# A change to a kernel

A Trainium2 kernel in raw Bass. Each change is traced through the code before it is run; then its result is given, and at the end why.

## The inputs

From the reference program:

~~~python
D_MODEL = 1024
BATCH = 1
SEQ = 512
DEPTH = 2
GRID_W = 64
CTX_LEN = 256
HEAD_DIM = 64
D_CONV = 512
CONV_K = 31
NA_HEADS = 8
NA_MAX_ROWS = 8
NA_COLS = 16
WA_HEADS = 8
WA_KV_HEADS = 2
WA_WINDOW = 128
WA_BLOCK = 128
ROPE_BASE = 10000.0
EPS = 1e-6
D_NA = NA_HEADS * HEAD_DIM
D_WA = WA_HEADS * HEAD_DIM
D_WA_KV = WA_KV_HEADS * HEAD_DIM
SPLIT_SIZES = (2 * D_CONV, D_CONV, D_NA, D_NA, D_NA, D_NA, D_WA, D_WA_KV, D_WA_KV, D_WA, 3 * D_MODEL)
D_IN = sum(SPLIT_SIZES)
SPLIT_POINTS = tuple(int(v) for v in np.cumsum(SPLIT_SIZES)[:-1])
SPLIT_STARTS = (0,) + SPLIT_POINTS
N_MIXERS = 2
LRU_WIDTH = 1280
LRU_BLOCKS = 10
LRU_BLOCK_W = LRU_WIDTH // LRU_BLOCKS
LRU_CONV = 4
LRU_C = 8.0
N_HEADS = 16
N_KV = 4
GROUP = N_HEADS // N_KV
N_BRANCH = 3
CMP_BLOCK = 32
CMP_STRIDE = 16
CMP_HIDDEN = 256
SEL_BLOCK = 64
N_SELECT = 8
WINDOW = 512
Q_BLOCK = 64
FORCED_BONUS = 1e4
NEG = -1e30
Q_COLS = N_HEADS * HEAD_DIM
KV_COLS = 2 * N_KV * HEAD_DIM
D_FF = 3072
FFN_CONV = 3
def setup_inputs(seed=0):
    out = dict(first_inputs(seed))
    for name, value in second_inputs(seed + 1).items():
        if name != "x":
            out[name + "_2"] = value
    return out
def setup_inputs(seed=0):
    import zlib
    import numpy as np
    out = dict(_drawn_inputs(seed))
    spreads = {}
    factors = {'norm_g': 8.0,
     'b_ada': 3.615,
     'conv_b': 8.0,
     'cln_g': 8.0,
     'cln_b': 8.0,
     'na_q_norm': 8.0,
     'na_k_norm': 8.0,
     'na_rpb': 8.0,
     'wa_q_norm': 8.0,
     'wa_k_norm': 8.0,
     'wa_sink': 8.0,
     'lru_gate_b_2': 180.096,
     'nsa_cmp_b1_2': 64.0,
     'ffn_conv_b_2': 30.648,
     'lru_norm_g_2': 64.0,
     'lru_conv_b_2': 64.0,
     'lru_gate_w_2': 47.424,
     'lru_a_param_2': 62.04,
     'nsa_norm_g_2': 8.0,
     'nsa_w_in_2': 3.337,
     'nsa_cmp_pos_2': 8.0,
     'nsa_cmp_w1_2': 5.437,
     'nsa_cmp_w2_2': 4.496,
     'nsa_w_out_2': 3.132,
     'ffn_norm_g_2': 8.0,
     'lru_w_in_2': 8.0,
     'lru_conv_w_2': 8.0,
     'lru_w_out_2': 8.0}
    for name, (base, spread) in spreads.items():
        noise = np.random.default_rng([zlib.crc32(name.encode()), seed]).standard_normal(out[name].shape)
        drawn = base * np.exp(spread * noise) if base else spread * noise
        out[name] = jnp.asarray(drawn.astype(out[name].dtype))
    for name, factor in factors.items():
        out[name] = (out[name] * factor).astype(out[name].dtype)
    return out
~~~

## The kernel

This version passes the check below. Parts that the changes do not touch are left out, as marked.

~~~python
import itertools
import math
from contextlib import ExitStack
import numpy as np
import concourse.bass as bass
from concourse import mybir
F32 = mybir.dt.float32
F32R = mybir.dt.float32r
ALU = mybir.AluOpType
ACT = mybir.ActivationFunctionType
AX = mybir.AxisListType
S = 512
NCTX = 256
NT = S + NCTX
EPS = 1e-6
NEG = -1e30
# ... lines 17 to 23 stand in the diff
                 (f"cln_g{_l}", 4), (f"cln_b{_l}", 4), (f"na_q{_l}", 1), (f"na_k{_l}", 1),
                 (f"wa_q{_l}", 1), (f"wa_k{_l}", 1), (f"sink{_l}", 8)]
SM_PARTS += [("lru_norm", 8), ("lru_conv_w", 40), ("lru_conv_b", 10), ("gate_b", 20), ("a_param", 10),
# ... lines 27 to 34 left out
SM_N = _n
# ... lines 36 to 44 left out
class Events:
# ... lines 46 to 48 left out
    def begin(self):
# ... lines 50 to 57 left out
    def did(self, name, *keys, by=1):
        n = self.count[name] = self.count.get(name, 0) + by
        self.latest[name.split("_")[0]] = (name, n)
        for k in keys:
            self.at.setdefault(k, []).append((name, n))
        return self.sem(name), by
    def here(self, who, key):
        if who in self.latest:
            self.at.setdefault(key, []).append(self.latest[who])
    def due(self, who, *keys):
        need, seen = {}, self.seen.setdefault(who, {})
        for k in listed(keys):
            for name, n in (self.known[k] if self.known is not None else ()):
                if n > seen.get(name, 0):
                    need[name] = seen[name] = n
        return [(self.sem(name), n) for name, n in sorted(need.items())]
# ... lines 74 to 77 left out
        self.slot, self.after = {}, {}
    def take(self, name):
        i = self.idle.pop(0)
        self.slot[name], self.after[name] = i, self.free[i]
    def release(self, name, *keys):
        i = self.slot[name]
        assert i not in self.idle
        self.idle.append(i)
        self.free[i] = list(keys)
    def of(self, name):
        return self.slots[self.slot[name]]
# ... lines 89 to 98 left out
        self.banks, self.free, self.held, self.after = banks, free, {}, {}
    def take(self, name, which):
        self.held[name] = which
        self.after[name] = listed([self.free[i] for i in which])
        for i in which:
            self.free[i] = None
    def release(self, name, *keys):
        for i in self.held[name]:
            self.free[i] = list(keys)
    def of(self, name):
        return self.banks[self.held[name][0]]
class Inert:
    def then_inc(self, sem, by): return self
    def wait_ge(self, sem, n): return self
    def matmul(self, *a, **k): return self
    def transpose(self, *a, **k): return self
    def activation(self, *a, **k): return self
    def preload_act_table_set(self, *a): return self
    def tensor_copy(self, *a, **k): return self
    def tensor_tensor(self, *a, **k): return self
    def tensor_scalar(self, *a, **k): return self
    def scalar_tensor_tensor(self, *a, **k): return self
# ... lines 121 to 125 left out
    def dma_start(self, *a, **k): return self
# ... lines 127 to 133 left out
R768 = [(0, 512, 0), (512, 256, 512)]
# ... lines 135 to 158 left out
class Plan:
    def __init__(self, PS, STAT, T, U):
        self.pairs, self.stat = Ring(PS), Ring(STAT)
        self.tmp = self.T_ring = Ring(T)
        self.W, self.wj, self.parts = [], {}, {}
        self.steps, self.sub = {}, {}
        self.orders, self.banks, self.pts = {}, {}, {}
        self.ticks = 0
        self.begin()
        for L in range(2):
            self.mix(L)
        self.tmp = Ring(U)
        sq = self.lru()
        sq = self.ffn(0, sq)
        sq = self.nsa(sq)
        sq = self.ffn(1, sq)
# ... lines 175 to 178 left out
    def chunk(self, name, part, args):
        self.wj[name, part] = len(self.W)
        self.W.append(args)
# ... lines 182 to 186 left out
    def squares(self, sq):
        self.pairs.take(("sq", sq))
    def square(self, sq, k):
        self.tmp.take(("sqt", sq, k))
        self.tmp.release(("sqt", sq, k), ("sqm", sq, k))
# ... lines 192 to 198 left out
    def root(self, sq, ntok):
        self.rsqrt(("root", sq), ("sq", sq))
    def rms(self, sq):
        for k in range(8):
            self.tmp.take(("h", sq, k))
# ... lines 204 to 210 stand in the diff
        self.pairs.take(("modt", L, c))
        self.tmp.release(("row", L, c), ("modt", L, c))
        self.pairs.release(("modt", L, c), ("modv", L, c))
    def tick(self, n):
        for _ in range(n):
            if self.ticks < 32:
                c, k = divmod(self.ticks, 8)
                if k == 0:
                    self.pairs.take(("mod", 1, c))
# ... lines 220 to 242 stand in the diff
        self.squares(("o", L))
        for m in range(8):
            nm = ("wo", L, m)
            self.linear(nm, [((f"w_o{L}", m, 0, 1024, 1), list(range(8)))])
            self.pairs.release(nm, ("x1", L, m))
# ... lines 248 to 258 left out
    def branch(self, L, br):
# ... lines 260 to 277 left out
        def tops(p, f):
            return [("max", L, br, p, f, j) for j in range(len(maxima(L, br)))]
        def rows(p, f):
            return [("tr", L, br, p, f, half) for half in range(2 if L == 0 else 1)]
        def used(p, f, among, after, pin):
            out = []
            for i in range(nst + 1):
                if i < nst:
                    out.append(("st", L, br, p, f, i))
                if i == 1 and br:
                    out.append(("es", L, br, p, f))
                if i:
                    out.append(("pv", L, br, p, f, i - 1))
                if i == after and among:
                    out.append(pin)
                if i >= after:
                    out += among[i - after:i - after + 1]
            return out + among[nst + 1 - after:] + ([("sink", L, br, p, f)] if br else []) + [("fin", L, br, p, f)]
        def heads(p):
            if p < 0:
                return []
            a, b = [None] * HOLDS[L][0], [None] * HOLDS[L][1]
# ... lines 300 to 306 stand in the diff
            held = min(1.0, 0.6 * (last - first) / max(hold, 1))
            when, t, n = {}, first, len(steps)
            for i, u in enumerate(extra):
# ... lines 310 to 399 left out
    def attn(self, L, br):
# ... lines 401 to 405 left out
        B = self.banks[L, br] = Banks([p2[:, 0:512], p2[:, 512:1024], p3[:, 0:512], p3[:, 512:1024]],
                                      [lent.free[0], lent.free[0], lent.free[1], lent.free[1]])
        pt = self.pts[L, br] = Ring([0, 1])
        turn, tmp, pairs = 0, self.tmp, self.pairs
        for u in order:
# ... lines 411 to 471 left out
            elif kind == "max":
                B.take(u, (2 + turn % 2,))
                B.release(u, ("mx",) + u[1:])
                turn += 1
# ... lines 476 to 481 stand in the diff
                B.take(u, (2 + (turn % 2),))
                turn += 1
                pt.take(u)
                B.release(u, ("ex",) + u[1:])
# ... lines 486 to 524 left out
        nm = ("rx", m)
# ... lines 526 to 544 left out
        sq = ("o", 1)
# ... lines 546 to 558 left out
    def nsa(self, sq):
        self.root_held(sq)
        turn = list(self.pairs.idle)
# ... lines 562 to 564 left out
        self.bank, self.mbank = Ring(banks[0:5], free[0:5]), Ring(banks[5:8], free[5:8])
# ... lines 566 to 575 left out
        bank, tmp = self.bank, self.tmp
# ... lines 577 to 590 left out
        elif u[0] in ("vt", "gt"):
# ... lines 592 to 726 left out
def build(nc, t, out):
    ctx = ExitStack()
    def sb(name, shape, dt=F32, stack=ctx):
        return stack.enter_context(nc.sbuf_tensor(name, shape, dt))
    with ctx:
        X = sb("X", [128, 8, S])
        RAW = [sb(f"RAW{i}", [128, 1024]) for i in range(NRAW)]
        WH = [sb(f"WH{i}", [128, 1024], F32R) for i in range(NSPL)]
        WL = [sb(f"WL{i}", [128, 1024], F32R) for i in range(NSPL)]
        CO = sb("CO", [128, 512])
        MODS = [sb(f"MOD{i}", [128, 24, 2]) for i in range(2)]
        AB = sb("AB", [128, 8, 2])
        EPSC = sb("EPSC", [128, 1])
        STAT = sb("STAT", [128, 8, 8])
        PS = ctx.enter_context(nc.psum_tensor("PS", [128, 4, 1024], F32))
        CS = sb("CS", [128, 16])
        C4 = sb("C4", [128, 8, 4], F32R)
        both = ExitStack()
        T = [sb(f"T{i}", [128, NT], F32, both) for i in range(6)]
# ... lines 746 to 755 stand in the diff
        for L in range(2):
            with ExitStack() as lay:
                ntk = NTK[L]
                HH[L] = sb(f"Hh{L}", [128, 8, NT], F32R, lay)
                HL[L] = sb(f"Hl{L}", [128, 8, NT], F32R, lay)
# ... lines 761 to 786 left out
                more = [("ID", [128, 128], F32R), ("MK", [128, 256], F32R), ("Ea", [128, 512], F32)]
# ... lines 788 to 842 left out
        ident, ones, bones, rmat = (CO[:, 128 * i:128 * i + 128] for i in range(4))
        sems = ExitStack()
        E = Events(lambda name: sems.enter_context(nc.semaphore("s_" + name)))
        did, due, here = E.did, E.due, E.here
        P = Plan([PS[:, i, :] for i in range(4)], [STAT[:, i, :] for i in range(8)], T, U)
        pairs, stat = P.pairs, P.stat
        def smc(a, b):
            return SMA[:, a:b] if a < SM_1 else SM[:, a - SM_1:b - SM_1]
        def sm(name, a=0, n=None):
            o, w = SM_AT[name]
            return smc(o + a, o + a + (w - a if n is None else n))
        def xa(k, a0, n):
            return X[:, k, a0:a0 + n] if a0 < S else XC2[:, k, a0 - S:a0 - S + n]
        def buf(name):
            return (P.T_ring if name in P.T_ring.slot else P.tmp).of(name)
        def was(name):
            return (P.T_ring if name in P.T_ring.slot else P.tmp).after[name]
        RANGES = {"in": R768, ("o", 0): R768, ("o", 1): R512, "lru": R512, ("f", 0): R512, "nsa": R512, ("f", 1): R512}
        done = {"act": 0, "dve": 0, "pool": 0, "sync": 0}
        rounded = [j for j, w in enumerate(P.W) if w[4]]
        half = {j: i % NSPL for i, j in enumerate(rounded)}
        earlier = {j: ("wfree", rounded[i - NSPL]) if i >= NSPL else None for i, j in enumerate(rounded)}
        def sp_loads(sp, upto):
            while done["sync"] <= min(upto, len(P.W) - 1):
                j = done["sync"]
                name, i, c0, n, _ = P.W[j]
                for w in due("sync", ("wlo", j - NRAW) if j >= NRAW else None):
                    sp.wait_ge(*w)
                sp.dma_start(RAW[j % NRAW][:, 0:n], t[name][i, :, c0:c0 + n]).then_inc(*did(f"q_w{j % NRAW}", ("raw", j), by=16))
                done["sync"] += 1
        def act_split(act, upto):
            while done["act"] <= min(upto, len(P.W) - 1):
                j = done["act"]
                n, how = P.W[j][3:5]
                if how:
                    for w in due("act", ("raw", j), earlier[j]):
                        act.wait_ge(*w)
                    act.activation(WH[half[j]][:, 0:n], RAW[j % NRAW][:, 0:n], ACT.Copy).then_inc(*did("act_whi", ("whi", j)))
                done["act"] += 1
        def dve_split(dve, upto):
            while done["dve"] <= min(upto, len(P.W) - 1):
                j = done["dve"]
                n, how = P.W[j][3:5]
                if how == 1:
                    for w in due("dve", ("whi", j)):
                        dve.wait_ge(*w)
                    dve.tensor_tensor(WL[half[j]][:, 0:n], RAW[j % NRAW][:, 0:n], WH[half[j]][:, 0:n].bitcast(F32), ALU.subtract).then_inc(*did("dve_wlo", ("wlo", j)))
                done["dve"] += 1
# ... lines 891 to 898 left out
        def pe_linear(pe, name, rhs, ranges, need, sq=None):
# ... lines 900 to 921 left out
        def act_square(act, sq, k, need):
            b = buf(("sqt", sq, k))
            for a0, n, c in RANGES[sq]:
                for w in due("act", need, was(("sqt", sq, k))):
                    act.wait_ge(*w)
                act.activation(b[:, a0:a0 + n], xa(k, a0, n), ACT.Square).then_inc(*did("act_sq", ("sqx", sq, k)))
        def pe_square(pe, sq, k):
            ps, b = pairs.of(("sq", sq)), buf(("sqt", sq, k))
            for a0, n, c in RANGES[sq]:
                for w in due("pe", ("sqx", sq, k), pairs.after["sq", sq], ("co",)):
                    pe.wait_ge(*w)
                pe.matmul(ps[:, c:c + n], ones, b[:, a0:a0 + n], start=(k == 0), stop=(k == 7)).then_inc(*did("pe_sq", ("sqm", sq, k)))
        def root_in(rs):
            return RI if rs in KEPT else buf((rs, "y"))
        def act_rsqrt(act, rs, n, load=True):
            y, v = root_in(rs), buf((rs, "v"))
            hs = [slice(0, n // 2), slice(n // 2, n)]
            if load:
                act.preload_act_table_set("natural_log_exp_and_others")
            for i, h in enumerate(hs):
                for w in due("act", (rs, "d", i), KEPT[rs] if rs in KEPT else was((rs, "y"))):
                    act.wait_ge(*w)
                act.activation(y[:, h], v[:, h], ACT.Ln).then_inc(*did("act_rs", (rs, "ln", i)))
            for i, h in enumerate(hs):
                for w in due("act", (rs, "ln", i)):
                    act.wait_ge(*w)
                act.activation(y[:, h], y[:, h], ACT.Exp, scale=-0.5).then_inc(*did("act_rs", (rs, "exp", i)))
        def dve_rsqrt(dve, rs, ps, n, scale, need):
            y, v, a = root_in(rs), buf((rs, "v")), buf((rs, "a"))
            hs = [slice(0, n // 2), slice(n // 2, n)]
            for i, h in enumerate(hs):
                for w in due("dve", need, was((rs, "v"))):
                    dve.wait_ge(*w)
                dve.tensor_scalar(v[:, h], ps[:, h], scale, EPS, ALU.mult, ALU.add).then_inc(*did("dve_rs", (rs, "d", i), (rs, "read")))
            for i, h in enumerate(hs):
                for w in due("dve", (rs, "exp", i), was((rs, "a"))):
                    dve.wait_ge(*w)
                dve.scalar_tensor_tensor(a[:, h], y[:, h], -0.5, y[:, h], ALU.mult, ALU.mult).then_inc(*did("dve_rs", (rs, "1", i)))
            for i, h in enumerate(hs):
                for w in due("dve", (rs, "1", i)):
                    dve.wait_ge(*w)
                dve.tensor_tensor(a[:, h], a[:, h], v[:, h], ALU.mult).then_inc(*did("dve_rs", (rs, "2", i)))
            for i, h in enumerate(hs):
# ... lines 965 to 972 stand in the diff
                    bi, lo, hi = bias_of(k, q), hl[:, k, a0:a0 + n], hh[:, k, a0:a0 + n].bitcast(F32)
                    for w in due("dve", ("hh", sq, k, q)):
                        dve.wait_ge(*w)
                    if bi is None:
                        dve.tensor_tensor(lo, h[:, a0:a0 + n], hi, ALU.subtract).then_inc(*did("dve_h", ("hl", sq, k)))
                    else:
# ... lines 979 to 1033 stand in the diff
                pe.wait_ge(*w)
            for m in range(6):
                mm = pe.transpose(ps[:, 4 * m:4 * m + 4], row[0:4, 128 * m:128 * m + 128], ident[0:4, 0:4])
            mm.then_inc(*did("pe_modt", ("modt", L, c)))
        def act_mod_end(act, L, c):
            for w in due("act", ("mm", L, c, 7), was(("row", L, c))):
                act.wait_ge(*w)
            act.activation(buf(("row", L, c))[0:4, 0:NT], pairs.of(("mod", L, c))[0:4, 0:NT], ACT.Copy).then_inc(*did("act_row", ("row", L, c)))
        def dve_mod_end(dve, L, c):
            p3 = pairs.of(("modt", L, c))[:, 0:24].rearrange("p (m q) -> p m q", m=6)
            dst = MODS[L][:, 6 * c:6 * c + 6, :]
            for w in due("dve", ("modt", L, c), ("sm",)):
                dve.wait_ge(*w)
            dve.tensor_tensor(dst, p3[:, :, 0:2], sm(f"b_ada{L}", 6 * c, 6).unsqueeze(2).broadcast_to([128, 6, 2]), ALU.add).then_inc(*did("dve_mod", ("modb", L, c)))
            for w in due("dve", ("modb", L, c)):
                dve.wait_ge(*w)
            dve.tensor_tensor(dst, dst, p3[:, :, 2:4], ALU.add).then_inc(*did("dve_mod", ("modv", L, c), ("mods", L)))
        cs3 = CS[:, :].rearrange("p (k q) -> p k q", k=8)
        def act_begin(act):
            for i in range(6):
                src = t["x"][128 * i:128 * i + 128, :] if i < 4 else t["ctx"][128 * (i - 4):128 * (i - 4) + 128, :]
                act.dma_start(XT[i][:, :], src).then_inc(*did(f"q_xt{i}", ("xt", i), by=16))
            for w in due("act", ("sm",)):
                act.wait_ge(*w)
            act.activation(CS[:, :], sm("cc"), ACT.Silu).then_inc(*did("act_cs", ("cs",)))
# ... lines 1059 to 1091 stand in the diff
                dve.wait_ge(*w)
            dve.scalar_tensor_tensor(C8[:, 0, :], ap_, -1.0, ap_, ALU.mult, ALU.max).then_inc(*did("dve_c8", ("c8", 0)))
            for w in due("dve", ("c8", 1)):
                dve.wait_ge(*w)
            dve.tensor_scalar(C8[:, 2, :], C8[:, 1, :], 2.0, None, ALU.add).then_inc(*did("dve_c8", ("c8", 2)))
# ... lines 1097 to 1107 left out
            dve.tensor_scalar(C8[:, 4, :], C8[:, 3, :], 1.0 / 19, 1.0 / 17, ALU.mult, ALU.add).then_inc(*did("dve_c8", ("c8p", 16)))
            for n in (15, 13, 11, 9, 7, 5, 3, 1):
# ... lines 1110 to 1114 left out
                dve.tensor_scalar(C8[:, 4, :], C8[:, 4, :], 1.0 / n, None, ALU.add).then_inc(*did("dve_c8", ("c8p", n - 1) if n > 1 else ("c8log",)))
# ... lines 1116 to 1170 left out
        def dve_taps(dve, L):
            cw = SM_AT[f"conv_w{L}"][0]
            for group in (((0,), (1,), (2,), (3,)) if L == 0 else ((0, 1), (2, 3))):
                for k in range(31):
                    for m in group:
                        for a0, n, o in segs(L):
                            src, wt = APD[L][m][:, o - 15 + k:o - 15 + k + n], smc(cw + 31 * m + k, cw + 31 * m + k + 1)
# ... lines 1178 to 1246 left out
        NM = STAT[:, :, :].rearrange("p a b -> p (a b)")
# ... lines 1248 to 1275 left out
        def pe_step(pe, L, u):
# ... lines 1277 to 1279 left out
            if nm[0] == "pj":
                br, m = nm[2], nm[3]
                xh, xl, need = AGH[L, br][:, k, :], AGL[L, br][:, k, :], (("ag", L, br, k), "lo")
            elif nm[0] == "pa":
                xh, xl, need = CGH[L][:, k, :], CGL[L][:, k, :], ("cgl", L, k)
            else:
                xh, xl, need = *hsrc(L)(k), hneed(L)(k)
# ... lines 1287 to 1293 left out
        def pe_attn(pe, L, br):
            here("pe", ("attn", L, br))
            B, it = P.banks[L, br], ticks()
            for u in P.orders[L, br]:
# ... lines 1298 to 1301 left out
                elif u[0] == "vt":
                    pe_values(pe, u[1])
                elif u[0] == "max":
# ... lines 1305 to 1310 stand in the diff
                    pe_mix_values(pe, L, br, u, B)
                elif u[0] == "sink":
                    pe_sink(pe, L, br, u)
# ... lines 1314 to 1393 left out
        def pe_mix_values(pe, L, br, u, B):
# ... lines 1395 to 1398 left out
            for i, (key, q0, n, c) in enumerate(parts[k]):
# ... lines 1400 to 1404 left out
                first = i == 0 if ctx_q else k == 0
# ... lines 1406 to 1426 left out
        def act_attn(act, L, br):
            ntk, it = NTK[L], ticks()
            here("act", ("attn", L, br))
            B = P.banks[L, br]
# ... lines 1431 to 1525 left out
        def act_rows(act, L, br, u, B):
            p, f, half = u[3:]
            a0, n = (512, 256) if half else (0, 512)
# ... lines 1529 to 1543 left out
        def act_fin(act, L, br, u):
# ... lines 1545 to 1549 left out
            act.activation(r, den, ACT.Ln).then_inc(*did("act_fin", ("ln",) + u[1:]))
            for w in due("act", ("ln",) + u[1:]):
                act.wait_ge(*w)
            act.activation(r, r, ACT.Exp, scale=-1.0).then_inc(*did("act_fin", ("r0",) + u[1:]))
        def dve_attn(dve, L, br, tg):
            ntk, it = NTK[L], ticks()
            here("dve", ("attn", L, br))
            B = P.banks[L, br]
            nt = 6 if L == 0 else 4
            for u in P.orders[L, br]:
# ... lines 1560 to 1568 left out
                elif u[0] == "set":
                    for w in due("dve", ("sm",), ("attn", L, br)):
                        dve.wait_ge(*w)
# ... lines 1572 to 1577 stand in the diff
                    dve_tick(dve, it, 1)
                elif u[0] == "modend":
                    dve_mod_end(dve, 1, u[2])
# ... lines 1581 to 1586 left out
                elif u[0] == "vout":
# ... lines 1588 to 1590 left out
                    dve.tensor_copy(dst, pairs.of((nm, "t"))[:, 0:NT].rearrange("p (b g d) -> p b g d", b=6, g=2)).then_inc(*did("dve_vt", (nm, "out")))
                elif u[0] == "max":
                    dve_max(dve, L, br, u, B)
                elif u[0] == "st":
                    if not br and 2 <= u[5] < 4:
# ... lines 1596 to 1598 left out
                        dve.tensor_tensor(ps, ps, BT[L][:, c:c + 512], ALU.add).then_inc(*did("dve_ba", ("ba",) + u[1:]))
# ... lines 1600 to 1614 left out
                elif u[0] in ("pjev", "paev"):
                    m, by, key = nm[3], ("cm" if u[0] == "paev" else "mg",) + nm[1:], "yc" if u[0] == "paev" else "yp"
# ... lines 1617 to 1636 left out
                dve.scalar_tensor_tensor(a[:, h], y[:, h], -0.5 / 64, y[:, h], ALU.mult, ALU.mult).then_inc(*did("dve_rs", (nm, "1", i)))
# ... lines 1638 to 1640 left out
                dve.scalar_tensor_tensor(a[:, h], ps[:, h], 64 * EPS, a[:, h], ALU.add, ALU.mult).then_inc(*did("dve_rs", (nm, "2", i), (nm, "read")))
# ... lines 1642 to 1644 left out
                dve.scalar_tensor_tensor(y[:, h], a[:, h], 1.5, y[:, h], ALU.add, ALU.mult).then_inc(*did("dve_rs", (nm, "3", i)))
# ... lines 1646 to 1648 left out
                dve.scalar_tensor_tensor(q0[:, h], q0[:, h], gain, y[:, h], ALU.mult, ALU.mult).then_inc(*did("dve_rs", (nm, "y")))
# ... lines 1650 to 1704 left out
        def pool_attn(pool, L, br):
# ... lines 1706 to 1710 left out
            turn, it = 0, ticks()
# ... lines 1712 to 1751 left out
        def pool_bias_by_key(pool, L, h, freed):
            for w in due("pool", freed):
                pool.wait_ge(*w)
            pool.dma_start(BT[L][:, :], t[f"bt{L}"][h, :, :]).then_inc(*did("q_bt", ("btab", L, h), by=16))
        def sp_attn(sp, L):
            sp_loads(sp, P.wj[("ak", L, 1, 0), 0] + 2)
            for w in due("sync", ("attn", L, 1)):
                sp.wait_ge(*w)
            sp.dma_start(RC[L][:, :], t["rope"][:, :]).then_inc(*did("q_rc", ("rope", L), by=16))
            sp.dma_start(PT[L, 1][0][:, 0:256], t["wmask"][:, :]).then_inc(*did("q_mk", ("wmask", L), by=16))
        def sp_lru(sp):
            sp_loads(sp, P.wj[("rx", 0), 0] + 2)
            for w in due("sync", ("mix", 1)):
                sp.wait_ge(*w)
            sp.dma_start(SM[:, :], t["sm"][:, SM_1:]).then_inc(*did("q_sm2", ("sm2",), by=16))
        def pe_mix(pe, L):
# ... lines 1768 to 1775 left out
            here("pe", ("mix", L))
            for w in due("pe", ("mix", L)):
                pe.wait_ge(*w)
        def act_mix(act, L):
# ... lines 1780 to 1789 stand in the diff
            for m in range(8):
                act_split(act, ahead(("wo", L, m)))
                if m:
                    act_square(act, ("o", L), m - 1, ("x1", L, m - 1))
            act_square(act, ("o", L), 7, ("x1", L, 7))
            here("act", ("mix", L))
            for w in due("act", ("mix", L)):
# ... lines 1797 to 1813 stand in the diff
            dve_attn(dve, L, 1, tg)
# ... lines 1815 to 1821 stand in the diff
            for w in due("dve", ("mix", L)):
                dve.wait_ge(*w)
        def pool_mix(pool, L):
# ... lines 1825 to 1843 left out
        def act_next(act, sq, m):
            if sq in NEXT:
                for w in due("act", ("x2", sq, m), ("lin", ("ao", sq, 0))):
                    act.wait_ge(*w)
                act.activation(XH[:, m, :], X[:, m, 0:S], ACT.Identity, scale=sm(NEXT[sq], m, 1)).then_inc(*did("act_h", ("xh", sq, m)))
# ... lines 1849 to 2064 left out
        NSN = ("f", 0)
# ... lines 2066 to 2086 left out
        def pool_nsa(pool):
# ... lines 2088 to 2095 left out
            turn = 0
# ... lines 2097 to 2418 left out
        def dve_nsa_out(dve, m):
            nm = ("n", m)
            ps, root = nbank.of(nm), (("root", NSN), "done")
# ... lines 2422 to 2532 left out
        LAST = ("f", 1)
        def pe_end(pe):
            for i in range(4):
# ... lines 2536 to 2540 left out
                mm.then_inc(*did("pe_x", ("ot2", i)))
        def act_end(act):
            act_rsqrt(act, ("root", LAST), S)
            for i in range(4):
                for w in due("act", ("ot2", i), ("stored", i - 2) if i >= 2 else None):
                    act.wait_ge(*w)
                act.activation(OU[i % 2][:, 512:1024], pairs.of(("out", i))[:, 512:1024], ACT.Copy).then_inc(*did("act_ou", ("ou", i)))
        def dve_end(dve):
            dve_rsqrt(dve, ("root", LAST), pairs.of(("sq", LAST)), S, 1.0 / 1024, ("sqm", LAST, 7))
            ri = buf((("root", LAST), "y"))
            for k in range(8):
                for w in due("dve", (("root", LAST), "done"), ("x2", LAST, k)):
                    dve.wait_ge(*w)
                dve.scalar_tensor_tensor(X[:, k, 0:S], X[:, k, 0:S], sm("final_g", k, 1), ri[:, 0:S], ALU.mult, ALU.mult).then_inc(*did("dve_fx", ("fx", k)))
# ... lines 2555 to 2558 left out
        def sp_end(sp):
            for i in range(4):
                for w in due("sync", ("ou", i)):
                    sp.wait_ge(*w)
                sp.dma_start(out[128 * i:128 * i + 128, :], OU[i % 2][:, :]).then_inc(*did(f"q_ou{i % 2}", ("stored", i), by=16))
            for w in due("sync", [("stored", i) for i in range(4)]):
# ... lines 2565 to 2571 stand in the diff
            pe_ffn(pe, 0)
            pe_nsa(pe)
            pe_ffn(pe, 1)
# ... lines 2575 to 2610 left out
        done.update(act=0, dve=0, pool=0, sync=0)
# ... lines 2612 to 2624 left out
def constants():
    co = np.zeros((128, 512), np.float32)
# ... lines 2627 to 2685 left out
    pairs = [(0, 0), (0, 3), (1, 0), (1, 1), (2, 1), (2, 2), (3, 2), (3, 3)]
    bt = np.concatenate([bias(tile[i], keys[128 * b:128 * b + 128]).transpose(0, 2, 1) for b, i in pairs], 2)
    return bs, bt
def pack(w):
    k, n = w.shape
    if n % 128:
        w = np.concatenate([w, np.zeros((k, 128 - n % 128), w.dtype)], 1)
        n = w.shape[1]
    return np.ascontiguousarray(w.reshape(k // 128, 128, n // 128, 128).transpose(2, 1, 0, 3).reshape(n // 128, 128, k))
def layout(i):
# ... lines 2696 to 2702 stand in the diff
        d[f"ffn_in{l}"] = pack(i["ffn_w_in_2"][l])
        d[f"ffn_out{l}"] = pack(i["ffn_w_out_2"][l])
    d["lru_in"] = pack(i["lru_w_in_2"][0])
    d["lru_out"] = pack(i["lru_w_out_2"][0])
# ... lines 2707 to 2710 left out
    sm = np.zeros((128, SM_N), np.float32)
# ... lines 2712 to 2757 left out
~~~

## The check

Each version is built for the chip and then run in the instruction-level simulator with its race detector on. The run must end, and the outputs must be finite and agree with the reference within bounds. A version can fail by a data race, a semaphore race, a deadlock, NaN or inf, wrong values, a read of memory that it has not written, or a refusal by the build. The simulator fills memory that was never written with NaN and refuses most reads of bytes that still belong to an earlier tile.

## Change 1, to the kernel above

~~~diff
--- before.py
+++ after.py
@@ -17,7 +17,7 @@
 FAR = 1e33
 NRAW = 3
 NSPL = 3
-NMOD = 9
+NMOD = 10
 SM_PARTS = [("cc", 16)]
 for _l in range(2):
     SM_PARTS += [(f"norm_g{_l}", 8), (f"b_ada{_l}", 24), (f"conv_w{_l}", 124), (f"conv_b{_l}", 4),
@@ -204,7 +204,8 @@
             if k:
                 self.tmp.release(("h", sq, k - 1), ("hl", sq, k - 1))
         self.tmp.release(("h", sq, 7), ("hl", sq, 7))
-        self.tmp.release((("root", sq), "y"), ("hl", sq, 7))
+        if sq != "in":
+            self.tmp.release((("root", sq), "y"), ("hl", sq, 7))
     def mod_end(self, L, c):
         self.tmp.take(("row", L, c))
         self.pairs.release(("mod", L, c), ("row", L, c))
@@ -220,23 +221,21 @@
                 self.chunk(("mod", 1, c, k), 0, ("w_ada1", 8 * c + k, 0, 768, 2))
                 self.ticks += 1
     def begin(self):
+        self.pairs.take("mod0")
         for i in range(6):
             self.pairs.take(("x", i))
             self.pairs.release(("x", i), ("x", i))
-        self.squares("in")
-        for k in range(8):
-            self.square("in", k)
-        self.root("in", NT)
-        for c in range(4):
-            self.pairs.take(("mod", 0, c))
-            self.mod_end(0, c)
+        self.pairs.take("roots0")
+        self.rms("in")
+        self.pairs.release("roots0", ("hx", "in", 7, 1))
+        self.pairs.release("mod0", ("ab0", 7))
     def win(self, name, L, col):
         self.linear(name, [((f"w_in{L}", col // 128, 0, 1024, 1), list(range(8)))])
     def mix(self, L):
         sq = "in" if L == 0 else ("o", 0)
         if L:
             self.root(sq, NT)
-        self.rms(sq)
+            self.rms(sq)
         self.conv(L)
         self.attn(L, 0)
         self.attn(L, 1)
@@ -300,7 +299,8 @@
             start = [5] + tops(0, 0) + a + rows(0, 0) + b if p == 0 else [2]
             ready = 19 if br else 22
             later = tops(p + 1, 0) if p < 3 else []
-            return start + used(p, 0, tops(p, 1), 1, 0) + a + rows(p, 1) + b + used(p, 1, later, 3, ready) + (a + rows(p + 1, 0) + b[1:] if later else [])
+            more = [[("gat", 2 * p + f)] if L == 0 and not br else [] for f in range(2)]
+            return start + more[0] + used(p, 0, tops(p, 1), 1, 0) + a + rows(p, 1) + more[1] + b + used(p, 1, later, 3, ready) + (a + rows(p + 1, 0) + b[1:] if later else [])
         def woven(steps, at, first, last, extra):
             units = sum(isinstance(u, tuple) for u in extra)
             hold = sum(u is None for u in extra)
@@ -476,6 +476,11 @@
             elif kind == "tr":
                 B.take(u, (2 + turn % 2,))
                 B.release(u, ("row",) + u[1:])
+                turn += 1
+            elif kind == "gat":
+                self.chunk(u, 0, ("w_ada0", 16 + nm, 0, 1024, 0))
+                B.take(u, (2 + turn % 2,))
+                B.release(u, ("gatv", nm))
                 turn += 1
             elif kind == "st":
                 p, f, k = u[3:]
@@ -746,10 +751,11 @@
         XC2 = sb("XC2", [128, 8, NCTX], F32, both)
         SMA = sb("SMA", [128, SM_1], F32, both)
         with ExitStack() as first:
-            MW = [sb(f"MW{i}", [128, NT], F32, first) for i in range(NMOD)]
-            MH = [sb(f"MH{i}", [128, NT], F32R, first) for i in range(3)]
-            ML = [sb(f"ML{i}", [128, NT], F32R, first) for i in range(3)]
+            sb("gapx", [128, 16 * NT], F32, first)
+            MW = [sb(f"MW{i}", [128, 1024], F32, first) for i in range(NMOD)]
             XT = [sb(f"XT{i}", [128, 1024], F32, first) for i in range(6)]
+            XQ = sb("XQ", [128, 1024], F32, first)
+            DG = sb("DG", [128, NT], F32, first)
         HH, HL, Y, CC, CSG, APD, CGH, CGL = ([None, None] for _ in range(8))
         OO, QA, QB, KA, KB, VV, QG, PT, AGH, AGL = ({} for _ in range(10))
         MKR, IDR, RC, ER, BS, BT = ([None, None] for _ in range(6))
@@ -965,8 +971,9 @@
                 for w in due("dve", (rs, "2", i)):
                     dve.wait_ge(*w)
                 dve.scalar_tensor_tensor(y[:, h], a[:, h], 1.5, y[:, h], ALU.add, ALU.mult).then_inc(*did("dve_rs", (rs, "done")))
-        def dve_rms(dve, sq, hh, hl, need, scale_of, bias_of):
-            ri = buf((("root", sq), "y"))
+        def dve_rms(dve, sq, hh, hl, need, scale_of, bias_of, split=None):
+            begin = sq == "in"
+            ri = pairs.of("roots0") if begin else buf((("root", sq), "y"))
             def low(k):
                 h = buf(("h", sq, k))
                 for q, (a0, n, c) in enumerate(RANGES[sq]):
@@ -979,55 +986,74 @@
                         dve.scalar_tensor_tensor(lo, h[:, a0:a0 + n], bi, hi, ALU.add, ALU.subtract).then_inc(*did("dve_h", ("hl", sq, k)))
             for k in range(8):
                 h = buf(("h", sq, k))
+                if begin and k in (2, 3, 5, 6):
+                    dve_block(dve, (0, 0, 4, 5, 0, 6, 7)[k])
                 for q, (a0, n, c) in enumerate(RANGES[sq]):
-                    for w in due("dve", (("root", sq), "done"), was(("h", sq, k)), need):
+                    for w in due("dve", ("ab0", k) if begin else (("root", sq), "done"), was(("h", sq, k)), need):
                         dve.wait_ge(*w)
                     dve.scalar_tensor_tensor(h[:, a0:a0 + n], xa(k, a0, n), scale_of(k, q), ri[:, a0:a0 + n], ALU.mult, ALU.mult).then_inc(*did("dve_h", ("hx", sq, k, q)))
                 if k:
                     low(k - 1)
+                if k == split:
+                    dve_split(dve, 1)
             low(7)
-        def act_rms(act, sq, hh, bias_of):
+        def act_rms(act, sq, hh, bias_of, split=None):
             for k in range(8):
                 h = buf(("h", sq, k))
                 for q, (a0, n, c) in enumerate(RANGES[sq]):
-                    for w in due("act", ("hx", sq, k, q)):
+                    for w in due("act", ("hx", sq, k, q), ("sh0", k) if sq == "in" else None):
                         act.wait_ge(*w)
                     if bias_of(k, q) is None:
                         act.activation(hh[:, k, a0:a0 + n], h[:, a0:a0 + n], ACT.Copy).then_inc(*did("act_h", ("hh", sq, k, q)))
                     else:
                         act.activation(hh[:, k, a0:a0 + n], h[:, a0:a0 + n], ACT.Identity, bias=bias_of(k, q)).then_inc(*did("act_h", ("hh", sq, k, q)))
+                if k == split:
+                    act_split(act, 1)
         def plain(name):
             return (lambda k, q: sm(name, k, 1)), (lambda k, q: None)
+        def block0(b):
+            return b // 2 + 8 * (b % 2)
+        def blocks_at(k):
+            return pairs.of("mod0")[:, 512 * (k % 2):512 * (k % 2) + 4]
         def sp_begin(sp):
             sp.dma_start(SMA[:, :], t["sm"][:, 0:SM_1]).then_inc(*did("q_sm", ("sm",), by=16))
             sp.dma_start(CO[:, :], t["co"][:, :]).then_inc(*did("q_co", ("co",), by=16))
-            for i in range(32):
-                for w in due("sync", ("ml", i - NMOD) if i >= NMOD else None):
+            for b in range(16):
+                for w in due("sync", ("mm0", b - NMOD) if b >= NMOD else None):
                     sp.wait_ge(*w)
-                sp.dma_start(MW[i % NMOD][:, :], t["w_ada0"][i, :, :]).then_inc(*did(f"q_mw{i % NMOD}", ("mw", i), by=16))
+                sp.dma_start(MW[b % NMOD][:, :], t["w_ada0"][block0(b), :, :]).then_inc(*did(f"q_mw{b % NMOD}", ("mw", b), by=16))
+                if b == 13:
+                    sp_loads(sp, 1)
         def pool_begin(pool):
             pool.memset(EPSC[:, :], EPS).then_inc(*did("pool_set", ("eps",)))
         def pe_begin(pe):
             for i in range(6):
-                ps = pairs.of(("x", i))
-                for w in due("pe", ("xt", i), ("co",), pairs.after["x", i]):
-                    pe.wait_ge(*w)
-                for k in range(8):
-                    mm = pe.transpose(ps[:, 128 * k:128 * k + 128], XT[i][:, 128 * k:128 * k + 128], ident)
-                mm.then_inc(*did("pe_x", ("xp", i)))
+                pe_turn(pe, i)
+                if i:
+                    pe_block(pe, i - 1)
+            for b in range(5, 8):
+                pe_block(pe, b)
+            ps = pairs.of("roots0")
+            for w in due("pe", ("dg",), ("co",), pairs.after["roots0"]):
+                pe.wait_ge(*w)
+            for a0, n, c in R768:
+                mm = pe.matmul(ps[:, c:c + n], ones, DG[:, a0:a0 + n], start=True, stop=True)
+            mm.then_inc(*did("pe_sq", ("roots",)))
+            for b in range(8, 16):
+                pe_block(pe, b)
+        def pe_turn(pe, i):
+            ps = pairs.of(("x", i))
+            for w in due("pe", ("xt", i), ("co",), pairs.after["x", i]):
+                pe.wait_ge(*w)
             for k in range(8):
-                pe_square(pe, "in", k)
-            for c in range(4):
-                for k in range(8):
-                    i = 8 * c + k
-                    ps = pairs.of(("mod", 0, c))
-                    for w in due("pe", ("ml", i), ("c4",), pairs.after["mod", 0, c]):
-                        pe.wait_ge(*w)
-                    for q, wt in enumerate((MH[i % 3], ML[i % 3])):
-                        for a0, n, o in R768:
-                            mm = pe.matmul(ps[0:4, o:o + n], C4[:, k, :], wt[:, a0:a0 + n], start=(k == 0 and q == 0), stop=(k == 7 and q == 1))
-                    mm.then_inc(*did("pe_mod", ("mm", 0, c, k), ("mfree", i)))
-                pe_mod_end(pe, 0, c)
+                mm = pe.transpose(ps[:, 128 * k:128 * k + 128], XT[i][:, 128 * k:128 * k + 128], ident)
+            mm.then_inc(*did("pe_x", ("xp", i)))
+        def pe_block(pe, b):
+            for w in due("pe", ("mw", b), ("cs",), ("ab0", b // 2 - 2) if b >= 4 else pairs.after["mod0"]):
+                pe.wait_ge(*w)
+            for k in range(8):
+                mm = pe.matmul(blocks_at(b // 2)[:, 2 * (b % 2):2 * (b % 2) + 2], MW[b % NMOD][:, 128 * k:128 * k + 128], CS[:, 2 * k:2 * k + 2], start=(k == 0), stop=(k == 7))
+            mm.then_inc(*did("pe_mod", ("mm0", b)))
         def pe_mod_end(pe, L, c):
             row, ps = buf(("row", L, c)), pairs.of(("modt", L, c))
             for w in due("pe", ("row", L, c), pairs.after["modt", L, c], ("co",)):
@@ -1059,33 +1085,58 @@
             for w in due("act", ("cs",)):
                 act.wait_ge(*w)
             act.activation(C4[:, :, 0:2], cs3, ACT.Copy).then_inc(*did("act_cs", ("c2",)))
-            for k in range(8):
-                act_square(act, "in", k, [("x", i) for i in range(6)])
-            act_rsqrt(act, ("root", "in"), NT)
-            for c in range(4):
-                for k in range(8):
-                    i = 8 * c + k
-                    for w in due("act", ("mw", i), ("mfree", i - 3) if i >= 3 else None):
-                        act.wait_ge(*w)
-                    act.activation(MH[i % 3][:, :], MW[i % NMOD][:, :], ACT.Copy).then_inc(*did("act_mh", ("mh", i)))
-                act_mod_end(act, 0, c)
+            act.preload_act_table_set("natural_log_exp_and_others")
+            for i in range(6):
+                for w in due("act", ("xt", i), ("xsum", i - 1) if i else None):
+                    act.wait_ge(*w)
+                act.activation(XQ[:, :], XT[i][:, :], ACT.Square, accum_out=NM[:, i:i + 1]).then_inc(*did("act_sq", ("xsum", i)))
+            for w in due("act", ("root0", 0)):
+                act.wait_ge(*w)
+            act.activation(NM[:, 16:22], NM[:, 8:14], ACT.Ln).then_inc(*did("act_rs", ("root0", 1)))
+            for w in due("act", ("root0", 1)):
+                act.wait_ge(*w)
+            act.activation(NM[:, 16:22], NM[:, 16:22], ACT.Exp, scale=-0.5).then_inc(*did("act_rs", ("root0", 2)))
+            act_rms(act, "in", HH[0], lambda k, q: MODS[0][:, k, q:q + 1], 5)
         def dve_begin(dve):
+            for w in due("dve", ("sm",)):
+                dve.wait_ge(*w)
+            dve.tensor_scalar(B1, sm("b_ada0", 8, 8), 1.0, None, ALU.add).then_inc(*did("dve_mod", ("b1",)))
             for i in range(6):
                 for w in due("dve", ("xp", i)):
                     dve.wait_ge(*w)
                 dst = X[:, :, 128 * i:128 * i + 128] if i < 4 else XC2[:, :, 128 * i - S:128 * i - S + 128]
                 dve.tensor_copy(dst, pairs.of(("x", i)).rearrange("p (k n) -> p k n", k=8)).then_inc(*did("dve_x", ("x", i)))
+                if i in (2, 4):
+                    dve_block(dve, i // 2 - 1)
             for w in due("dve", ("c2",)):
                 dve.wait_ge(*w)
             dve.tensor_tensor(C4[:, :, 2:4], cs3, C4[:, :, 0:2].bitcast(F32), ALU.subtract).then_inc(*did("dve_c4", ("c4",)))
-            dve_rsqrt(dve, ("root", "in"), pairs.of(("sq", "in")), NT, 1.0 / 1024, ("sqm", "in", 7))
-            for c in range(4):
-                for k in range(8):
-                    i = 8 * c + k
-                    for w in due("dve", ("mh", i)):
-                        dve.wait_ge(*w)
-                    dve.tensor_tensor(ML[i % 3][:, :], MW[i % NMOD][:, :], MH[i % 3][:, :].bitcast(F32), ALU.subtract).then_inc(*did("dve_ml", ("ml", i)))
-                dve_mod_end(dve, 0, c)
+            for w in due("dve", [("xsum", i) for i in range(6)]):
+                dve.wait_ge(*w)
+            dve.tensor_scalar(NM[:, 8:14], NM[:, 0:6], 1.0 / 1024, EPS, ALU.mult, ALU.add).then_inc(*did("dve_rs", ("root0", 0)))
+            for w in due("dve", ("root0", 2)):
+                dve.wait_ge(*w)
+            dve.scalar_tensor_tensor(NM[:, 24:30], NM[:, 16:22], -0.5, NM[:, 16:22], ALU.mult, ALU.mult).then_inc(*did("dve_rs", ("root0", 3)))
+            for w in due("dve", ("root0", 3)):
+                dve.wait_ge(*w)
+            dve.tensor_tensor(NM[:, 24:30], NM[:, 24:30], NM[:, 8:14], ALU.mult).then_inc(*did("dve_rs", ("root0", 4)))
+            for w in due("dve", ("root0", 4)):
+                dve.wait_ge(*w)
+            dve.scalar_tensor_tensor(NM[:, 16:22], NM[:, 24:30], 1.5, NM[:, 16:22], ALU.add, ALU.mult).then_inc(*did("dve_rs", ("root0", 5)))
+            for i in range(6):
+                for w in due("dve", ("root0", 5), ("co",)):
+                    dve.wait_ge(*w)
+                dve.tensor_scalar(DG[:, 128 * i:128 * i + 128], ident, NM[:, 16 + i:17 + i], None, ALU.mult).then_inc(*did("dve_rs", ("dg",)))
+            dve_block(dve, 2)
+            dve_block(dve, 3)
+            dve_rms(dve, "in", HH[0], HL[0], [("roots",)] + [("x", i) for i in range(6)], lambda k, q: AB[:, k, q:q + 1], lambda k, q: MODS[0][:, k, q:q + 1], 5)
+        B1 = MODS[0][:, 8:16, 0]
+        def dve_block(dve, k):
+            ps = blocks_at(k)
+            for w in due("dve", ("mm0", 2 * k + 1), ("b1",)):
+                dve.wait_ge(*w)
+            dve.tensor_scalar(MODS[0][:, k, :], ps[:, 0:2], sm("b_ada0", k, 1), None, ALU.add).then_inc(*did("dve_mod", ("sh0", k)))
+            dve.tensor_scalar(AB[:, k, :], ps[:, 2:4], B1[:, k:k + 1], sm("norm_g0", k, 1), ALU.add, ALU.mult).then_inc(*did("dve_mod", ("ab0", k)))
         def dve_softplus(dve):
             ap_ = sm("a_param")
             for w in due("dve", ("sm2",)):
@@ -1305,6 +1356,13 @@
                     pe_max(pe, L, br, u, B)
                 elif u[0] == "tr":
                     pe_rows(pe, L, br, u, B)
+                elif u[0] == "gat":
+                    j = P.wj[u, 0]
+                    for w in due("pe", ("raw", j), ("cs",), B.after[u]):
+                        pe.wait_ge(*w)
+                    for k in range(8):
+                        mm = pe.matmul(B.of(u)[:, 0:2], RAW[j % NRAW][:, 128 * k:128 * k + 128], CS[:, 2 * k:2 * k + 2], start=(k == 0), stop=(k == 7))
+                    mm.then_inc(*did("pe_gat", ("wlo", j), u))
                 elif u[0] == "st":
                     pe_scores(pe, L, br, u, B)
                 elif u[0] == "pv":
@@ -1572,6 +1630,10 @@
                     dve.tensor_scalar(QG[L, br][:, :], sm(f"wa_q{L}" if br else f"na_q{L}"), 0.125, None, ALU.mult).then_inc(*did("dve_qg", ("qg", L, br)))
                 elif u[0] == "taps":
                     next(tg)
+                elif u[0] == "gat":
+                    for w in due("dve", u):
+                        dve.wait_ge(*w)
+                    dve.tensor_scalar(MODS[0][:, 16 + nm, :], B.of(u)[:, 0:2], sm("b_ada0", 16 + nm, 1), None, ALU.add).then_inc(*did("dve_mod", ("gatv", nm)))
                 elif u[0] in ("ln1", "ln2", "ln3", "ln4"):
                     dve_ln(dve, L, u)
                 elif u[0] == "tick":
@@ -1780,10 +1842,7 @@
             sq = "in" if L == 0 else ("o", 0)
             if L:
                 act_rsqrt(act, ("root", sq), NT)
-            else:
-                act_split(act, 1)
-                here("act", ("fence",))
-            act_rms(act, sq, HH[L], lambda k, q: MODS[L][:, k, q:q + 1])
+                act_rms(act, sq, HH[L], lambda k, q: MODS[L][:, k, q:q + 1])
             act_conv(act, L)
             act_attn(act, L, 0)
             act_attn(act, L, 1)
@@ -1797,17 +1856,13 @@
                 act.wait_ge(*w)
         def dve_mix(dve, L):
             sq = "in" if L == 0 else ("o", 0)
-            if L == 0:
-                dve_split(dve, 1)
-                here("dve", ("fence",))
-            for q in range(2):
-                for w in due("dve", ("mods", L), ("sm",)):
-                    dve.wait_ge(*w)
-                dve.scalar_tensor_tensor(AB[:, :, q], MODS[L][:, 8:16, q], 1.0, sm(f"norm_g{L}"), ALU.add, ALU.mult).then_inc(*did("dve_ab", ("ab", L)))
             if L:
+                for q in range(2):
+                    for w in due("dve", ("mods", L), ("sm",)):
+                        dve.wait_ge(*w)
+                    dve.scalar_tensor_tensor(AB[:, :, q], MODS[L][:, 8:16, q], 1.0, sm(f"norm_g{L}"), ALU.add, ALU.mult).then_inc(*did("dve_ab", ("ab", L)))
                 dve_rsqrt(dve, ("root", sq), pairs.of(("sq", sq)), NT, 1.0 / 1024, ("sqm", sq, 7))
-            need = [("ab", L), ("fence",)] + ([("x", i) for i in range(6)] if L == 0 else [("x1", 0, m) for m in range(8)])
-            dve_rms(dve, sq, HH[L], HL[L], need, lambda k, q: AB[:, k, q:q + 1], lambda k, q: MODS[L][:, k, q:q + 1])
+                dve_rms(dve, sq, HH[L], HL[L], [("ab", L)] + [("x1", 0, m) for m in range(8)], lambda k, q: AB[:, k, q:q + 1], lambda k, q: MODS[L][:, k, q:q + 1])
             tg = dve_taps(dve, L)
             dve_conv(dve, L, tg)
             dve_attn(dve, L, 0, tg)
@@ -1815,7 +1870,7 @@
             for m in range(8):
                 dve_split(dve, ahead(("wo", L, m)))
                 for q, (a0, n, c) in enumerate(RX[L]):
-                    for w in due("dve", ("lin", ("wo", L, m))):
+                    for w in due("dve", ("lin", ("wo", L, m)), ("gatv", m) if L == 0 else None):
                         dve.wait_ge(*w)
                     dve.scalar_tensor_tensor(xa(m, a0, n), pairs.of(("wo", L, m))[:, a0:a0 + n], MODS[L][:, 16 + m, q:q + 1], xa(m, a0, n), ALU.mult, ALU.add).then_inc(*did("dve_x1", ("x1", L, m)))
             here("dve", ("mix", L))
@@ -2565,7 +2620,6 @@
                 sp.wait_ge(*w)
         def tensor_program(pe):
             pe_begin(pe)
-            here("pe", ("fence",))
             pe_mix(pe, 0)
             pe_mix(pe, 1)
             pe_lru(pe)
@@ -2696,7 +2750,7 @@
     d = dict(constants())
     d["x"], d["ctx"] = i["x"][0], i["ctx"][0]
     for l in range(2):
-        d[f"w_ada{l}"] = i["w_ada"][l].reshape(8, 128, 4, 768).transpose(2, 0, 1, 3).reshape(32, 128, 768)
+        d[f"w_ada{l}"] = i["w_ada"][l].reshape(8, 128, 4, 768).transpose(2, 0, 1, 3).reshape(32, 128, 768) if l else pack(i["w_ada"][l])
         for n in ("w_in", "w_proj_a", "w_proj_b", "w_proj_c", "w_o"):
             d[f"{n}{l}"] = pack(i[n][l])
         d[f"bs{l}"], d[f"bt{l}"] = neighbours(i["na_rpb"][l])
~~~

### Trace

1. Hunks in order.
   - NMOD goes from 9 to 10.
   - `rms` keeps the root "y" release only for `sq != "in"`.
   - Plan `begin` takes pairs "mod0", x0..x5 and "roots0", then calls `rms("in")`.
   - `heads` inserts ("gat", 2p+f) for L=0, br=0. Plan `attn` gives gat a w_ada0 chunk and bank 2 or 3.
   - SBUF gains gapx, a wider MW, XQ and DG, and loses MH and ML.
   - `dve_rms` and `act_rms` get the begin path and a `split`.
   - `sp_begin`, `pe_begin`, `act_begin` and `dve_begin` are rewritten. gat branches appear on PE and DVE.
   - The fences go, x1 waits on gatv, and w_ada0 becomes packed.

2. Space, in bytes per partition.
   - X 16384, RAW 12288, WH+WL 24576, CO 2048, both MODS 384, AB 64, EPSC 4, STAT 256, CS 64, C4 128. Together 56196.
   - T 18432, XC2 8192, SMA 4*(16+2*180)=1504. Running total 84324.
   - First stack: gapx 49152, MW 40960, XT 24576, XQ 4096, DG 3072, together 121856.
   - The total is 206180 against about 208 KiB. It fits, with about 6,650 left for padding.

3. Weight layout. `pack` of [1024, 3072] gives (24, 128, 1024), with column 128*k+n of block m holding row 128k+p. `MW[..][:, 128*k:128*k+128]` against `CS[:, 2*k:2*k+2]` therefore gives output features on 128 partitions and 2 columns. `block0(0)=0`, `block0(1)=8`, `block0(15)=15`: even is shift, odd is scale. Gates are 16+nm with nm 0..7. `(ps + B1)*norm_g` with B1 = b+1 matches the removed formula. The operands are fp32, stationary 128 columns, output in PSUM: legal.

4. Pair ring, four slots. mod0 takes 0; x0, x1, x2 take 1, 2, 3; x3, x4, x5 take 1, 2, 3 again, after copies 0, 1, 2; roots0 takes 1 after copy 3. `pe_turn` waits on `pairs.after["x", i]`, and the roots matmul waits on `pairs.after["roots0"]`. PE therefore never overwrites an uncopied transpose.

5. Does `start=True` of an odd block destroy the even block in its bank? By the Trainium skill's PSUM page, starting a group clears the written bits of the bank, not the data. The even block has already run k=0..7, so its columns 0:2 stay. Block 2k writes bank k%2 and waits on ("ab0", k-2), the previous reader there. b=4 waits ab0 0, b=6 waits ab0 1, b=14 waits ab0 5. DVE reads block k only after mm0 2k+1. The next bank PE fills meanwhile is the other one, so there is no collision.

6. Deadlock in the beginning?
   - PE: turn0, turn1, block0, turn2, block1, turn3, block2, turn4, block3, turn5, block4, blocks 5..7, roots, blocks 8..15.
   - DVE: copies 0..2, block(0) needing mm0 1 (before turn3), copies 3 and 4, block(1) needing mm0 3 (after turn4 only), copy 5, the roots, DG, then block(2) and block(3).
   - PE blocks 4 to 7 need ab0 0 and 1, both issued before DG. Roots need dg, issued before block(2).
   - In `dve_rms`, k=2,3,5,6 run blocks 4,5,6,7, needing mm0 9, 11, 13, 15, whose own waits are ab0 2..5. Each is issued earlier. No cycle.

7. MW slots: b=10 waits mm0 0, and b=15 waits mm0 5. The second increment on q_mw0 is issued after PE consumed the first, so the count is unambiguous. `sp_loads(sp, 1)` at b=13 follows a wait on mm0 3 only, and RAW 0 and 1 are free.

8. Roots. Square with `accum_out=NM[:, i:i+1]` sums 1024 features per token. The six writes of XQ are chained by `("xsum", i - 1)`. NM 8:14 is v, 16:22 is y, 24:30 is a; every read has a root0 wait, same-engine ones too. DG is ident times y, and ones.T @ DG puts y[n] on all partitions, in halves of 512 and 256 in separate banks. DVE then reads `ri` as its single PSUM input. All bytes of NM used are written first; accum output needs no seed by the per-instruction description.

9. AB and MODS as scalars: `hx` waits ("ab0", k). sh0 k has a lower count on the same dve_mod semaphore, so `low` also sees its bias. ACT waits ("sh0", k) explicitly. B1 occupies 8:16, which shifts 0:8 and gates 16:24 never touch. The AB code in `dve_mix`, now under `if L`, no longer reads it for layer 0.

10. Splits at k=5. ACT does hh 5, then whi 0 and 1. DVE has issued hx 5 before `dve_split` waits on whi, and DVE's earlier low(4) needs only hh 4. ACT reaches the split without needing anything later from DVE.

11. Fence removal. Previously hx waited until ACT, DVE and PE were past the beginning. Now ACT writes HH[0] while PE may still read MW for blocks 8..15. Do they overlap? HH[0] and HL[0] are 2*8*768*4 = 49152 bytes, exactly `gapx`. They lie at the start of the same stack region, so they miss MW, XT, XQ and DG. Buffers above them hold conv and attention data. Writers fed by a linear wait on a PE matmul behind block 15, and that linear's hh operands are behind ACT's squares. DVE's DG was read before roots. That closes for such writers.

12. Other writers of that region include pool memsets and table loads (APD pads, BS/BT). Pool's mix lines and the conv lines are left out. One that waited only on an early hx would now race with MW reads; none is printed. A remaining wait on ("fence",) is likewise unseen. `sp_attn` waits on ("attn", L, 1), which is late.

13. gat steps. PE waits raw j, cs and `B.after[u]`, then signals ("wlo", j) and u. DVE waits u and writes gatv, which releases the bank. Sync reloads the slot for j+3 after wlo j, so RAW stays valid for PE. how=0 keeps j out of `rounded`, so WH slots rotate unchanged. Raw j needs wlo j-3, an earlier chunk in plan order. Eight steps are made (p 0..3, f 0..1), covering m=0..7. x1 waits ("gatv", m). `nm` must be u[1]; its assignment is left out, though `nm[3]` for pjev fits it. The `ahead` distance is unseen too; a distance of two chunks cannot block.

14. Plan consistency. `rms("in")` no longer releases a root that was never taken. T slots start free for h. C4 is still written in full for layer 1. Layer 1's `need` loses only the fence, which layer-1 order already implies through x1.

15. Weighing. No printed line fails. The riskiest new access is ACT's write of HH[0] while PE reads MW, closed by `sb("gapx", [128, 16 * NT], F32, first)`. The residual risk is an unseen early writer above HL[0], which would be a data race. The forecast is a pass.

Verdict before the run: it passes the check (chance of passing: 71 in 100).

### Result

The version passed the check. It also gave the right result on a Trainium2 chip.

## Why change 1 passed

A near version failed with a data race:

~~~text
PsumBankConflict: PSUM bank conflict (core 0): DVE READ(PS) and the earlier PE WRITE(PS) both use PSUM bank 0, partitions 0-31, and nothing orders them: the earlier instruction is PE instruction #99 and engine DVE is only synchronized with PE instructions through #80.
Prior Instruction I-168 :  PE Matmult out=[dt.float32@PS_set+12:[[4096, 128], [1, 2]]] in=[dt.float32@CS_set+4:[[16, 128], [1, 2]], dt.float32@MW6_set+256:[[1024, 128], [1, 128]]] start_tensor_calc=False stop_tensor_calc=False tile_size=(128, 128) tile_position=(0, 0) 
[cut]
~~~

From that version to this one (the hunks that bear on the fault; one other is left out):

~~~diff
--- before.py
+++ after.py
@@ -987,6 +987,6 @@
             for k in range(8):
                 h = buf(("h", sq, k))
-                if begin:
-                    dve_block(dve, k)
+                if begin and k in (2, 3, 5, 6):
+                    dve_block(dve, (0, 0, 4, 5, 0, 6, 7)[k])
                 for q, (a0, n, c) in enumerate(RANGES[sq]):
                     for w in due("dve", ("ab0", k) if begin else (("root", sq), "done"), was(("h", sq, k)), need):
@@ -1014,4 +1014,6 @@
         def block0(b):
             return b // 2 + 8 * (b % 2)
+        def blocks_at(k):
+            return pairs.of("mod0")[:, 512 * (k % 2):512 * (k % 2) + 4]
         def sp_begin(sp):
             sp.dma_start(SMA[:, :], t["sm"][:, 0:SM_1]).then_inc(*did("q_sm", ("sm",), by=16))
@@ -1030,5 +1032,5 @@
                 if i:
                     pe_block(pe, i - 1)
-            for b in range(5, 9):
+            for b in range(5, 8):
                 pe_block(pe, b)
             ps = pairs.of("roots0")
@@ -1038,5 +1040,5 @@
                 mm = pe.matmul(ps[:, c:c + n], ones, DG[:, a0:a0 + n], start=True, stop=True)
             mm.then_inc(*did("pe_sq", ("roots",)))
-            for b in range(9, 16):
+            for b in range(8, 16):
                 pe_block(pe, b)
         def pe_turn(pe, i):
@@ -1048,8 +1050,8 @@
             mm.then_inc(*did("pe_x", ("xp", i)))
         def pe_block(pe, b):
-            for w in due("pe", ("mw", b), ("cs",), pairs.after["mod0"]):
+            for w in due("pe", ("mw", b), ("cs",), ("ab0", b // 2 - 2) if b >= 4 else pairs.after["mod0"]):
                 pe.wait_ge(*w)
             for k in range(8):
-                mm = pe.matmul(pairs.of("mod0")[:, 2 * b:2 * b + 2], MW[b % NMOD][:, 128 * k:128 * k + 128], CS[:, 2 * k:2 * k + 2], start=(k == 0), stop=(k == 7))
+                mm = pe.matmul(blocks_at(b // 2)[:, 2 * (b % 2):2 * (b % 2) + 2], MW[b % NMOD][:, 128 * k:128 * k + 128], CS[:, 2 * k:2 * k + 2], start=(k == 0), stop=(k == 7))
             mm.then_inc(*did("pe_mod", ("mm0", b)))
         def pe_mod_end(pe, L, c):
@@ -1102,4 +1107,6 @@
                 dst = X[:, :, 128 * i:128 * i + 128] if i < 4 else XC2[:, :, 128 * i - S:128 * i - S + 128]
                 dve.tensor_copy(dst, pairs.of(("x", i)).rearrange("p (k n) -> p k n", k=8)).then_inc(*did("dve_x", ("x", i)))
+                if i in (2, 4):
+                    dve_block(dve, i // 2 - 1)
             for w in due("dve", ("c2",)):
                 dve.wait_ge(*w)
@@ -1121,15 +1128,14 @@
                     dve.wait_ge(*w)
                 dve.tensor_scalar(DG[:, 128 * i:128 * i + 128], ident, NM[:, 16 + i:17 + i], None, ALU.mult).then_inc(*did("dve_rs", ("dg",)))
-            for w in due("dve", ("sm",)):
-                dve.wait_ge(*w)
-            dve.tensor_scalar(B1, sm("b_ada0", 8, 8), 1.0, None, ALU.add).then_inc(*did("dve_mod", ("b1",)))
+            dve_block(dve, 2)
+            dve_block(dve, 3)
             dve_rms(dve, "in", HH[0], HL[0], [("roots",)] + [("x", i) for i in range(6)], lambda k, q: AB[:, k, q:q + 1], lambda k, q: MODS[0][:, k, q:q + 1], 5)
         B1 = MODS[0][:, 8:16, 0]
         def dve_block(dve, k):
-            ps = pairs.of("mod0")
+            ps = blocks_at(k)
             for w in due("dve", ("mm0", 2 * k + 1), ("b1",)):
                 dve.wait_ge(*w)
-            dve.tensor_scalar(MODS[0][:, k, :], ps[:, 4 * k:4 * k + 2], sm("b_ada0", k, 1), None, ALU.add).then_inc(*did("dve_mod", ("sh0", k)))
-            dve.tensor_scalar(AB[:, k, :], ps[:, 4 * k + 2:4 * k + 4], B1[:, k:k + 1], sm("norm_g0", k, 1), ALU.add, ALU.mult).then_inc(*did("dve_mod", ("ab0", k)))
+            dve.tensor_scalar(MODS[0][:, k, :], ps[:, 0:2], sm("b_ada0", k, 1), None, ALU.add).then_inc(*did("dve_mod", ("sh0", k)))
+            dve.tensor_scalar(AB[:, k, :], ps[:, 2:4], B1[:, k:k + 1], sm("norm_g0", k, 1), ALU.add, ALU.mult).then_inc(*did("dve_mod", ("ab0", k)))
         def dve_softplus(dve):
             ap_ = sm("a_param")
~~~

The place most easily broken is the PSUM pair "mod0", which PE fills with blocks while DVE reads earlier ones. Two lines hold it. `blocks_at(k)` puts block pair k in the bank of column 512*(k % 2). `("ab0", b // 2 - 2) if b >= 4` makes PE wait for the last DVE read of that bank: b=4 waits for ab0 0, b=14 for ab0 5. DVE in turn waits `("mm0", 2 * k + 1)`. While DVE reads pair k, PE can be at most in pair k+1, which lies in the other bank.

The near version wrote every block to `[:, 2 * b:2 * b + 2]`, all in one bank, and PE's only wait for that PSUM pair was `pairs.after["mod0"]`. Its message names a PE Matmult writing at `PS_set+12` with `MW6_set+256`: column 12 is block 6, k=2. A DVE read in bank 0 had synchronised with PE only through #80, and the write is #99. The columns are disjoint, but the bank and partitions 0-31 are shared. The message does not print the DVE instruction; it is likely a `dve_block` read of an earlier pair.

The deciding rule is in the message and in the Trainium skill's PSUM page: two engines must be ordered per bank and quadrant, not per address.

The trace in hindsight. The forecast was right. Step 5 decided it, with the bank alternation and the ab0 waits; step 6 showed that those waits close no cycle.

Step 11 holds on the printed lines: `gapx` is the first allocation of the `first` stack, `HH[L]` and `HL[L]` are the first two of the `lay` stack that follows it, and both come to 49152 bytes.

Steps 12 and 13 rested on left-out lines: other early writers, remaining fence waits, `nm`, and the reach of `ahead`. The pass settles these for the simulator, and the chip run gave the right result.

To carry over. When one PSUM tile is filled by PE in pieces while DVE drains earlier pieces, check that each PE write waits for the last DVE read of the same bank, even where the columns differ.
